# A change to a kernel

A Trainium2 kernel in Tile. Each change is traced through the code before it is run; then its result is given, and at the end why.

## The inputs

From the reference program:

~~~python
D_MODEL = 1024
BATCH = 1
SEQ = 1024
DEPTH = 1
N_META = 16
GLA_WIDTH = D_MODEL // 2
GLA_HEADS = 4
GLA_DV = GLA_WIDTH // GLA_HEADS
GLA_DK = GLA_DV // 2
GLA_QK = GLA_HEADS * GLA_DK
GATE_RANK = 16
GATE_NORM = 16.0
CHUNK = 64
SUB = 16
CONV_CH = D_MODEL - GLA_WIDTH
CONV_K = 3
D_FF = 4 * D_MODEL
EPS = 1e-6
PROJ_SIZES = (GLA_QK, GLA_QK, GLA_WIDTH, GLA_WIDTH, GATE_RANK, CONV_CH, CONV_CH, CONV_CH)
PROJ_WIDTH = 2 * GLA_QK + 2 * GLA_WIDTH + GATE_RANK + 3 * CONV_CH
_first_inputs = first_inputs
_narrow_inputs = first_inputs
HEAD_DIM = 64
W_FOX = (D_MODEL * 3 // 8) // HEAD_DIM * HEAD_DIM
N_HEADS_FOX = W_FOX // HEAD_DIM
CONV_CH_2 = D_MODEL // 4
W_DIL = D_MODEL - W_FOX - CONV_CH_2
N_HEADS_DIL = W_DIL // HEAD_DIM
DILATION_PAIRS = ((128, 1), (512, 4), (2048, 16))
CONV_K_2 = 31
FFN_CONV_K = 3
D_FF_2 = ((8 * D_MODEL // 3 + 127) // 128) * 128
Q_BLOCK = 128
OFF_QA = 0
OFF_KA = OFF_QA + W_FOX
OFF_VA = OFF_KA + W_FOX
OFF_FA = OFF_VA + W_FOX
def setup_inputs(seed=0):
    out = dict(first_inputs(seed))
    for name, value in second_inputs(seed + 1).items():
        if name != "x":
            out[name + "_2"] = value
    for name, value in third_inputs(seed + 2).items():
        if name != "x":
            out[name + "_3"] = value
    return out
def setup_inputs(seed=0):
    import zlib
    import numpy as np
    out = dict(_drawn_inputs(seed))
    spreads = {}
    factors = {'norm1_pre_3': 3.638, 'norm1_post_3': 3.91, 'b_pool_3': 3.636}
    for name, (base, spread) in spreads.items():
        noise = np.random.default_rng([zlib.crc32(name.encode()), seed]).standard_normal(out[name].shape)
        drawn = base * np.exp(spread * noise) if base else spread * noise
        out[name] = jnp.asarray(drawn.astype(out[name].dtype))
    for name, factor in factors.items():
        out[name] = (out[name] * factor).astype(out[name].dtype)
    return out
~~~

## The kernel

This version passes the check below. Parts that the changes do not touch are left out, as marked.

~~~python
from contextlib import ExitStack
import numpy as np
import concourse.bass as bass
import concourse.tile as tile
from concourse import mybir
F32 = mybir.dt.float32
F32R = mybir.dt.float32r
BF16 = mybir.dt.bfloat16
U8 = mybir.dt.uint8
AF = mybir.ActivationFunctionType
ALU = mybir.AluOpType
PSUM = bass.MemoryType.PSUM
# ... lines 13 to 16 left out
KT = 8
# ... lines 18 to 113 left out
class Stream:
# ... lines 115 to 124 left out
    def add(self, ap, n, phase, **kw):
        u = Unit(ap, n, phase, **kw)
        u.idx = len(self.seq)
        self.seq.append(u)
# ... lines 129 to 133 left out
        u.at = self.k.pe
        self.nd += 1
    def _split(self):
# ... lines 137 to 149 left out
        while self.nd <= self.ns:
# ... lines 151 to 164 left out
        while self.nd < min(self.ns + 2, len(self.seq)):
# ... lines 166 to 171 left out
    def get(self, u):
        while self.ns <= u.idx:
# ... lines 174 to 184 left out
class Kern:
    def __init__(self, tc, a, out):
        self.tc, self.nc, self.a, self.out = tc, tc.nc, a, out
        self.bgs = []
# ... lines 189 to 199 left out
    def pool(self, name, bufs=1, space=None, side="left"):
# ... lines 201 to 205 left out
        self.stacks.append(es)
# ... lines 207 to 209 left out
    def after(self, extra):
        return max(max(self.clk.values()) - self.pe, 0.0) + extra
# ... lines 212 to 239 left out
    def ps(self):
        self.mmps.append(self.mmps.pop(0))
        return self.mmps[-1].tile([P, 512], F32, tag="mm", name="mm")
    def ax(self):
        while self.axps[0] in self.held:
            self.axps.append(self.axps.pop(0))
        self.axps.append(self.axps.pop(0))
# ... lines 247 to 252 left out
    def hold(self):
        while sum(p not in self.held for p in self.axps) < 2:
# ... lines 255 to 257 left out
        self.held = {p: x for p, x in self.held.items() if x is not t}
    def flex(self, mm=0, ax=0, **other):
# ... lines 260 to 263 left out
        assert all(p in self.axps for p in self.held)
# ... lines 265 to 272 left out
        for i in range(ax):
            p, e = self.pool("flex_ax%d" % i, 1, PSUM)
            self.flex_es.insert(0, e)
            self.axps.append(p)
    def bg(self, gen):
        self.bgs.append(gen)
        self.due[gen] = 0.0
        return gen
    def fine(self, timed=True, force=False):
        for g in list(self.bgs):
# ... lines 283 to 286 left out
            if r is self:
                self.bgs.remove(g)
# ... lines 289 to 293 left out
    def wait(self, *gens):
        while any(g in self.bgs for g in gens) if gens else self.bgs:
# ... lines 296 to 304 left out
    def fm(self, u, ps, c0, c1, ks=range(KT), first=True, last=True):
# ... lines 306 to 329 left out
        for i, (c0, c1) in enumerate(chunks):
# ... lines 331 to 376 left out
    def acc(self):
        return self.ssp.tile([P, 1024], F32, tag="u", name="acc")
    def sq_add(self, acc, x, i, o=0, scale=1.0, eng=None):
        n = x.shape[-1]
        if i == 0 or i == KT - 1:
            d = o + 512 * (i > 0)
            self.act(acc[:, d:d + n], x, AF.Square, scale=scale)
        else:
            t = self.tp.tile([P, 512], F32, tag="t", name="sq")[:, :n]
            self.act(t, x, AF.Square, scale=scale)
            s = acc[:, o:o + n]
            self.tt(s, s, t, ALU.add, eng or self.nc.gpsimd)
    def acc_sums(self, ps, acc, o, n):
        self.col_sums(ps, acc[:, o:o + n], acc[:, 512 + o:512 + o + n])
    def norm_apply(self, part, rows, g, shift=None):
        half, c0, c1 = part
# ... lines 393 to 405 left out
        for k in range(KT):
            t = self.tp.tile([P, 512], F32, tag="t", name="nt")[:, :n]
            self.stt(t, self.X[half][:, k, o:o + n], g[:, k:k + 1], rows, ALU.mult, ALU.mult)
# ... lines 409 to 413 left out
    def norm_gen(self, part, acc, g, shift=None, first=2.0):
        half, c0, c1 = part
        n = c1 - c0
        yield self.after(first)
        ps = self.ax()
        self.acc_sums(ps, acc, c0 - half * 512, n)
        r = self.var_rstd(ps[:, :n // P], n // P, D)
        yield self.after(2.0)
        pb = yield from self.hold()
        self.row_bcast(r, pb, n // P)
        yield from self.norm_apply(part, pb[:, :n], g, shift)
        self.free(pb)
    def norm2_gen(self, part, a1, a2, g12, shift, g1):
        half, c0, c1 = part
        n, o = c1 - c0, c0 - half * 512
        yield self.after(2.0)
# ... lines 430 to 435 left out
        yield self.after(3.5)
        pb = yield from self.hold()
        self.row_bcast(r12, pb, n // P)
        yield from self.norm_apply(part, pb[:, :n], g12, shift)
# ... lines 440 to 443 left out
        else:
            yield from self.scale_x(half, g1)
            self.dma(self.out[:, :, c0:c1], self.X[half])
    def keep_x(self, half):
        c = half * 512
        for k in (0, 4):
            self.dma(self.xd[:, k:k + 4, c:c + 512], self.X[half][:, k:k + 4])
    def load_x(self, a=None):
        for half in (0, 1):
            c = half * 512
            for k in (0, 4):
                self.dma(self.X[half][:, k:k + 4], (self.xd if a is None else a)[:, k:k + 4, c:c + 512])
    def scale_x(self, half, g1, first=0.0):
        yield first
        pb = yield from self.hold()
        self.row_bcast(self.r1[half], pb)
        for k in range(KT):
            x = self.X[half][:, k]
# ... lines 462 to 466 left out
    def ada_unit(self, u):
        m = u.col
        acc = self.adap.tile([P, P], F32, tag="ada", name="ada")
        for k in range(KT):
            w = u.raw[:, k * P:(k + 1) * P]
            if k == 0:
                self.ts(acc, w, self.silc[:, 0:1], None, ALU.mult, ALU.bypass)
            else:
                self.stt(acc, w, self.silc[:, k:k + 1], acc, ALU.mult, ALU.add)
        self.ada_pend.append((m, acc, self.pe))
    def ada_flush(self, wait=8.0):
        while self.ada_pend and self.pe >= self.ada_pend[0][2] + wait:
            m, acc, _ = self.ada_pend.pop(0)
            ps = self.ax()
            self.mm(ps[:, 0:1], acc, self.ones[:, 0:1], True, True)
            self.tt(self.mod[:, m:m + 1], ps[:, 0:1], self.col("b_ada_3", m), ALU.add)
    CHUNKS = {"f1": [4] * 8, "f2": [4, 4, 4, 3, 3, 4], "f3": [4] * 8}
    PARTS = ((0, 0, 512), (1, 512, 768), (1, 768, 1024))
    def setup(self, blocks):
# ... lines 486 to 490 left out
        self.mod = self.cst.tile([P, 48], F32, name="mod")
        self.silc = self.cst.tile([P, 8], F32, name="silc")
        for n in ("g12", "gA", "gg", "g2", "gp"):
# ... lines 494 to 507 left out
        self.held = {}
# ... lines 509 to 511 left out
        self.norms = {}
# ... lines 513 to 528 left out
        def ffn(n, ph, up, down, per, with_ada=0):
            c = 0
            for m in self.CHUNKS[n]:
# ... lines 532 to 539 left out
                for i in range(m):
                    S.setdefault(n + "d", []).append(W.add(a[down][c + i], D, ph))
# ... lines 542 to 553 left out
        if 2 in blocks:
            view3("g2", "b2", "w2_g")
# ... lines 556 to 569 left out
    def open_x(self):
        xp, e1 = self.pool("xp", 1, None, "right")
        self.X = [xp.tile([P, KT, 512], F32, name="X%d" % h) for h in (0, 1)]
# ... lines 573 to 586 left out
    def open_ffn(self):
        gp, e = self.pool("gp", 1, None, "right")
        self.G = [gp.tile([P, 2, 4, 512], F32R, name="G%d" % h) for h in (0, 1)]
# ... lines 590 to 599 left out
    def proj(self, us, evac, tail, ks=range(KT), cut=0, need=None, limit=2):
# ... lines 601 to 606 left out
        self.norms = {}
        if cut:
            for m, _ in order[:4]:
                cut_ps.append(self.ps())
# ... lines 611 to 613 left out
        for i, (m, p) in enumerate(order):
            u = W.get(us[m])
            half, c0, c1 = part = self.PARTS[p]
# ... lines 617 to 628 left out
            evac(m, part, ps, got[p])
# ... lines 630 to 632 left out
            if got[p] == KT:
                self.norms[p] = self.bg(tail(part))
    def ffn(self, name, up, add, tail, quarters=False):
# ... lines 636 to 638 left out
        for n in self.CHUNKS[name]:
# ... lines 640 to 644 left out
            for part in self.PARTS if last and quarters else ((0, 0, 512), (1, 512, 1024)):
                half, c0, c1 = part
                g = slice(c0 - half * 512, c1 - half * 512)
                for m in range(KT):
# ... lines 649 to 659 left out
                    while m == 0 and self.unsummed:
                        self.fine(False, True)
                    add(m, part, ps, first, last)
                    W.tick()
                    self.step()
                if last:
                    self.unsummed = True
                    self.norms[half] = self.bg(tail(part))
    def up_relu2(self, mts, U):
        W = self.W
        def one(i, m, part):
            half, c0, c1 = part
# ... lines 672 to 683 left out
        if mts[0] == 0:
            for p, part in enumerate(self.PARTS):
                self.wait(self.norms[p])
                for i, m in enumerate(mts):
                    one(i, m, part)
            W.limit = 8
        else:
            for i, m in enumerate(mts):
                for part in ((0, 0, 512), (1, 512, 1024)):
                    one(i, m, part)
    def add_x(self, acc, scaled=False):
        rows = []
        def evac(m, part, ps, i):
            half, c0, c1 = part
            o = c0 - half * 512
            if i == 0 and o == 0:
                acc.append(self.acc())
                if scaled:
                    rows.append(self.hold_now())
                    self.row_bcast(self.r1[half], rows[half])
            x = self.X[half][:, m, o:o + c1 - c0]
# ... lines 705 to 709 left out
            self.sq_add(acc[half], x, i, o)
        return evac
    def add_ffn(self, a1, a2, g):
        def add(m, part, ps, first, last):
            half, c0, c1 = part
            o = c0 - half * 512
            x = self.X[half][:, m, o:o + c1 - c0]
            self.tt(x, x, ps, ALU.add)
            if last:
                if m == 0 and o == 0:
                    a1.append(self.acc())
                    a2.append(self.acc())
                self.sq_add(a1[half], x, m, o)
                self.sq_add(a2[half], x, m, o, g[:, m:m + 1], self.nc.vector)
# ... lines 724 to 755 left out
    def block1(self):
# ... lines 757 to 759 left out
        gp, gp_es = self.pool("gla")
        V = gp.tile([P, 9, 512], F32, name="V")
        q = gp.tile([P, 2, T], F32, name="q")
        kk = gp.tile([P, 2, T + NM], F32, name="kk")
        b = gp.tile([P, 2, T + NM], F32, name="b")
        dec = gp.tile([P, 2, 17], F32, name="dec")
        lvl = gp.tile([P, 7, P], U8, name="lvl")
# ... lines 767 to 795 left out
        def norms():
# ... lines 797 to 805 left out
        self.bg(norms())
# ... lines 807 to 812 left out
        for t in range(9):
            t0, n = t * P, (P if t < 8 else NM)
            while ready[0] <= (t if t < 2 else t // 2 + 1):
# ... lines 816 to 927 left out
        acc = []
        self.proj(S["o1"], self.add_x(acc),
                  lambda part: self.norm_gen(part, acc[part[0]], self.cols("norm_mlp_w")),
# ... lines 931 to 936 left out
        self.ffn("f1", self.up_relu2, self.add_ffn(a1, a2, g),
                 lambda part: self.norm2_gen(part, a1[part[0]], a2[part[0]], self.g12, None, g))
    def gla(self, V, q, kk, b, sg, dec, lvl):
# ... lines 940 to 981 left out
        def ahead():
            if todo and len(fs) < 2:
                fs.append(elem(*todo.pop(0)))
# ... lines 985 to 1001 left out
        for gi in range(4):
# ... lines 1003 to 1005 left out
            for par in range(2):
                t = gw.tile([P, 2, 2, P], F32, tag="A", name="At")
                nc.gpsimd.memset(t, 0.0)
                At.append(t)
# ... lines 1010 to 1037 left out
            for i in range(2):
# ... lines 1039 to 1047 left out
                for c in range(2):
# ... lines 1049 to 1053 left out
                    st.append(hs)
# ... lines 1055 to 1088 left out
    def block2(self):
# ... lines 1090 to 1112 left out
        def conv():
            for m in range(2):
                while done[0] <= m:
# ... lines 1116 to 1169 left out
        for half, (c0, c1) in enumerate(self.CH2):
            for j in range(4):
                u, m = W.get(S["g2"][j]), j // 2
# ... lines 1173 to 1187 left out
            if not half and 1 in self.norms:
                self.wait(self.norms[1])
# ... lines 1190 to 1207 left out
        def qk(u, i, scale, dst):
# ... lines 1209 to 1214 left out
            yield from self.feat(u, self.CH2, ev)
        def pair(i):
            yield from qk(S["qk2"][2 * i], i, 0.125, 0)
            yield from qk(S["qk2"][2 * i + 1], i, 1.0, 2)
# ... lines 1219 to 1260 left out
        def dense():
            yield from values(S["vb2"], 384, 1)
            for i in (3, 4, 5):
                yield from pair(i)
# ... lines 1265 to 1279 left out
        at = dict(qd=qd, vd=vd, augA=augA, augB=augB, yf=yf, identb=identb, fox=fox, dil=dil, sk=sk,
                  ep=ep, yp=yp)
# ... lines 1282 to 1292 left out
        for light in self.attention(at):
            i += light
            while nd < min(i * 0.25, 20):
# ... lines 1296 to 1312 left out
        acc = []
        self.proj(S["o2"], self.add_x(acc, True),
                  lambda part: self.norm_gen(part, acc[part[0]], self.cols("ln2_g_2")),
# ... lines 1316 to 1322 left out
        def tail(part):
            half = part[0]
            if half == 0:
                self.ada_flush(0)
                self.ts(self.gA, self.mod[:, 8:16], 1.0, 1.0, ALU.mult, ALU.add)
                self.tt(self.gA, self.gA, self.cols("norm1_pre_3"), ALU.mult)
                self.tt(self.g12, self.gA, g, ALU.mult)
            return self.norm2_gen(part, a1[half], a2[half], self.g12, self.mod[:, 0:8], g)
# ... lines 1331 to 1333 left out
    def up_conv(self, mts, U):
# ... lines 1335 to 1342 left out
        def conv(u, ps, c0=0, c1=T, y=None):
# ... lines 1344 to 1361 left out
        for j, m in enumerate(mts):
            if m == 0:
                p = [new(), new()]
                t = [None, None]
                for k, (_, c0, c1) in enumerate(self.PARTS):
                    self.wait(self.norms[k])
# ... lines 1368 to 1380 left out
    def wait_branch(self, half):
        while half not in self.branches or self.branches[half] in self.bgs:
            self.fine(False, True)
    def attention(self, at):
# ... lines 1385 to 1413 left out
        def scores(c, j):
# ... lines 1415 to 1434 left out
            nc.vector.tensor_reduce(out=c["mx"][:, col:col + 1], in_=ps, axis=mybir.AxisListType.X,
# ... lines 1436 to 1452 left out
        for kt in range(8):
            if kt < 4:
                ST += [(kt, kt * P, 512 - kt * P), (kt, 512, 512)]
            else:
                ST.append((kt, kt * P, T - kt * P))
        def probs(c, j):
# ... lines 1459 to 1475 left out
            c["e"].append(e)
        def probs2(c, j):
# ... lines 1478 to 1482 left out
            c["p"].append((ph, pl))
# ... lines 1484 to 1510 left out
        def divide(y, br, t, half):
            yield self.after(0.5)
# ... lines 1513 to 1521 left out
            yield self.after(1.5)
# ... lines 1523 to 1530 left out
        def branch(br, y, half):
# ... lines 1532 to 1538 left out
            yield self.after(0.8)
# ... lines 1540 to 1542 left out
            yield self.after(2.0)
# ... lines 1544 to 1600 left out
    def block3(self):
        nc, W, S, a = self.nc, self.W, self.S, self.a
        v, gp = nc.vector, nc.gpsimd
# ... lines 1604 to 1617 left out
        def consts():
# ... lines 1619 to 1623 left out
            for h in range(4):
                self.tt(ws[:, h], ws[:, h], tril, ALU.mult, gp)
            self.tt(self.gg, self.mod[:, 16:24], self.cols("norm1_post_3"), ALU.mult, gp)
            self.ts(self.g2, self.mod[:, 32:40], 1.0, 1.0, ALU.mult, ALU.add, gp)
            self.tt(self.g2, self.g2, self.cols("norm2_pre_3"), ALU.mult, gp)
            self.tt(self.gp, self.mod[:, 40:48], self.cols("norm2_post_3"), ALU.mult, gp)
        def norm_v(g):
# ... lines 1631 to 1634 left out
            for t in range(4 * g, 4 * g + 4):
# ... lines 1636 to 1638 left out
                self.tt(x, x, lnv[:, 0], ALU.mult, gp)
# ... lines 1640 to 1642 left out
        for t in range(8):
            if t == 4 and 1 in self.norms:
                self.wait(self.norms[1])
            ps = self.ps()
            self.tm(us, 512, t * P, t * P + P, [(ps, 0, 512)])
            if t == 7:
                for u in us:
                    W.done(u)
            self.act(vg[:, t], ps, AF.Gelu_apprx_tanh)
            v.bn_stats(out=s6[:, t], in_=vg[:, t])
            v.bn_aggr(out=mv[:, t], in_=s6[:, t])
            if t == 0:
                consts()
            if t % 4 == 3:
                self.bg(norm_v(t // 4))
            W.tick()
            self.step()
        self.close_x()
        zp, zp_es = self.pool("zb", 1, None, "right")
        zb = zp.tile([P, 4, T], F32, name="zb")
        wab = [zp.tile([P, T], F32, name="w%d" % i) for i in (0, 1)]
        wpl = zp.tile([P, 4, P], F32, name="wpl")
        rcn = zp.tile([P, 4, 16], F32, name="rcn")
        self.dma(wpl, a["w_pool"])
        self.dma(rcn, a["rcnt"])
        def pools():
            for g in range(4):
                while ready[0] <= g:
                    yield
                z, w, k = zb[:, g], 2 << g, 1
                src, (dst, oth) = z, wab
                while k < w:
                    self.tt(dst[:, k:], src[:, k:], src[:, :T - k], ALU.add, gp if k == 2 else None)
                    gp.tensor_copy(out=dst[:, :k], in_=src[:, :k])
                    src, dst, oth = dst, (oth if k == 1 else src), dst
                    k *= 2
                    yield
                self.tt(dst[:, :16], src[:, :16], rcn[:, g], ALU.mult, gp)
                self.tt(dst[:, :16], dst[:, :16], z[:, :16], ALU.subtract, gp)
                self.stt(dst[:, 16:], src[:, 16:], 1.0 / w, z[:, 16:], ALU.mult, ALU.subtract)
                yield
                yield
                for c0, c1 in self.CH2:
                    ps = self.ax()
                    self.mm(ps, wpl[:, g], dst[:, c0:c1], True, True)
                    self.ts(z[:, c0:c1], ps, self.col("b_pool_3", g), self.col("pool_scale_3", g),
                            ALU.add, ALU.mult)
                yield
        def spatial():
            for h in range(4):
                for g, (c0, c1) in enumerate(self.CH2):
                    while ready[1] <= 2 * h + g:
                        yield
                    ps = self.ax()
                    p3 = ps.rearrange("p (a b) -> p a b", b=P)
                    for c in range(4):
                        self.mm(p3[:, c], vg[:, g * 4 + c, h * P:(h + 1) * P], ws[:, h], True, True)
                    t = self.tp.tile([P, 512], F32, tag="t", name="sgt")
                    self.tt(t.rearrange("p (a b) -> p a b", b=P),
                            bsp[:, h, None, :].to_broadcast([P, 4, P]), p3, ALU.add)
                    y = u_[:, h, c0:c1]
                    self.tt(y, y, t, ALU.mult)
                    if h == 3:
                        self.split(self.Hh[:, 3, c0:c1], self.Hl[:, 3, c0:c1], y)
                        ready[2] = g + 1
                    yield
        ready = [0, 0, 0]
        pl = pools()
        self.bg(pl)
        for j in range(4):
            self.run_(self.feat(S["u3"][j], self.CH2,
                                lambda ps, c0, c1: self.act(zb[:, j, c0:c1], ps, AF.Copy)))
            ready[0] = j + 1
        sp = spatial()
        self.bg(sp)
        def ev(ps, c0, c1):
            self.act(u_[:, j, c0:c1], ps, AF.Gelu_apprx_tanh)
            if j == 3:
                self.wait(pl)
                for k in (4, 5, 6, 7, 0, 1, 2):
                    src = zb[:, k - 4, c0:c1] if k > 3 else u_[:, k, c0:c1]
                    self.split(self.Hh[:, k, c0:c1], self.Hl[:, k, c0:c1], src, gp if k % 2 else None)
            ready[1] += 1
        for j in range(4):
# ... lines 1727 to 1733 stand in the diff
        def evac(m, part, ps, i):
            half, c0, c1 = part
            o = c0 - half * 512
            if not M:
                self.wait(sp)
                for e in (bp_es, tp_es):
                    e.close()
                self.open_x()
                self.open_ring("o3", "f3")
                self.hp, e = self.pool("hp", 1, None, "right")
                self.ffn_es.insert(0, e)
                M.extend(self.hp.tile([P, KT, 512], F32, tag="h%d" % h, name="M%d" % h) for h in (0, 1))
                self.load_x()
                sx.extend(self.bg(self.scale_x(h, self.xg, 14.0 + 12.0 * h)) for h in (0, 1))
            if i == 0 and o == 0:
                acc.append(self.acc())
            x = M[half][:, m, o:o + c1 - c0]
            self.act(x, ps, AF.Copy)
            self.sq_add(acc[half], x, i, o)
        def post(part):
            half, c0, c1 = part
            n, o = c1 - c0, c0 - half * 512
            yield self.after(2.0)
            ps = self.ax()
# ... lines 1758 to 1764 stand in the diff
                if k < KT:
                    m = M[half][:, k, o:o + n]
                    self.stt(m, m, self.gg[:, k:k + 1], pb[:, :n], ALU.mult, ALU.mult)
                if 1 <= k <= KT:
# ... lines 1769 to 1778 stand in the diff
        self.G = [self.hp.tile([P, 2, 4, 512], F32R, tag="h%d" % h, name="G%d" % h) for h in (0, 1)]
        ac = []
        def add(m, part, ps, first, last):
            half, c0, c1 = part
            o = c0 - half * 512
            x = self.X[half][:, m, o:o + c1 - c0]
            if first:
                self.act(x, ps, AF.Copy)
            else:
                self.tt(x, x, ps, ALU.add)
            if last:
                if m == 0 and o == 0:
                    ac.append(self.acc())
                if m == 0 and not xr:
                    take_slots()
                self.sq_add(ac[half], x, m, o)
        xr = []
        def take_slots():
            ts = []
            for q in "AB":
                while W.free[q] and len(ts) < 8:
                    W.free[q] -= 1
                    for n in ("hi", "lo"):
                        t = W.pools[q].tile([P, UW], F32R, tag=n, name="xr").bitcast(F32)[:, :T]
                        t = t.rearrange("p (a b) -> p a b", b=512)
                        k = len(ts)
                        self.dma(t, self.xd[:, k:k + 2, 0:512])
                        ts.extend((t[:, 0], t[:, 1]))
            xr.append(ts)
        def tail(part):
            half, c0, c1 = part
            n, o = c1 - c0, c0 - half * 512
            self.unsummed = False
            if half and len(xr) < 2:
                t = self.hp.tile([P, KT, 512], F32, tag="h0", name="xr")
                self.dma(t, self.xd[:, :, 512:])
                xr.append([t[:, k] for k in range(KT)])
            yield self.after(1.0)
            ps = self.ax()
            self.acc_sums(ps, ac[half], o, n)
            r = self.var_rstd(ps[:, :n // P], n // P, D)
            yield self.after(2.0)
            pb = yield from self.hold()
            self.row_bcast(r, pb, n // P)
            for k in range(KT + 1):
                if k < KT:
                    f = self.X[half][:, k, o:o + n]
                    self.stt(f, f, self.gp[:, k:k + 1], pb[:, :n], ALU.mult, ALU.mult)
                if k:
                    f = self.X[half][:, k - 1, o:o + n]
                    x = xr[half][k - 1]
                    self.tt(f, f, x[:, o:o + n], ALU.add, gp if not half or k % 2 else None)
                    self.dma(self.out[:, k - 1, c0:c1], f)
                yield 1.2 * n / 512
            self.free(pb)
        self.ffn("f3", self.up_relu2, add, tail, quarters=True)
    def enter(self, g, shift=None):
        self.flex(mm=2, ax=2)
        self.open_x()
        for half in (0, 1):
            self.dma(self.X[half], self.a["xT"][:, :, half * 512:half * 512 + 512])
            acc = self.acc()
            for k in range(KT):
                self.sq_add(acc, self.X[half][:, k], k)
            self.bg(self.norm_gen((half, half * 512, half * 512 + 512), acc, g, shift))
            self.drain()
            self.keep_x(half)
            self.nc.vector.memset(self.r1[half], 1.0)
        self.xg = self.ones[:, 0:8]
    def run(self, blocks):
        with self.tc.manual_schedule():
            self.setup(blocks)
            if 1 in blocks:
                self.block1()
            else:
                self.load_consts()
                self.act(self.silc, self.cols("c_3"), AF.Silu)
                self.flex(mm=2, ax=2)
                self.adap, es = self.pool("adap0", 3)
                while self.W.seq[self.W.ns].kind != "w":
# ... lines 1859 to 1864 left out
                else:
                    self.ts(self.gA, self.mod[:, 8:16], 1.0, 1.0, ALU.mult, ALU.add)
                    self.tt(self.gA, self.gA, self.cols("norm1_pre_3"), ALU.mult)
                    self.enter(self.gA, self.mod[:, 0:8])
# ... lines 1869 to 1877 left out
def kernel(**inputs):
    import concourse.bacc as bacc
    from concourse.bass_utils import run_bass_kernel_spmd
# ... lines 1881 to 1891 left out
~~~

## The check

Each version is built for the chip and then run in the instruction-level simulator with its race detector on. The run must end, and the outputs must be finite and agree with the reference within bounds. A version can fail by a data race, a semaphore race, a deadlock, NaN or inf, wrong values, a read of memory that it has not written, or a refusal by the build. The simulator fills memory that was never written with NaN and refuses most reads of bytes that still belong to an earlier tile. Tile gives a tile its slot at its first write; tiles of one tag take their slots in the order in which the code first writes them, while other ready work may be reordered; a deadlock over slots is found when the kernel is built.

## Change 1, to the kernel above

~~~diff
--- before.py
+++ after.py
@@ -1727,7 +1727,7 @@
             self.run_(self.feat(S["u3"][4 + j], self.CH2, ev))
         zp_es.close()
         ks = (4, 5, 6, 7, 0, 1, 2, 3)
-        M, acc, sx = [], [], []
+        M, acc, sx, posted = [], [], [], []
         def need(half):
             while ready[2] <= half:
                 self.fine(False, True)
@@ -1758,7 +1758,10 @@
             self.acc_sums(ps, acc[half], o, n)
             r = self.var_rstd(ps[:, :n // P], n // P, D)
             self.wait(sx[half])
-            yield self.after(2.0)
+            yield self.after(1.8)
+            p = self.PARTS.index(part)
+            while p == 1 and self.norms[0] in self.bgs or p == 2 and 1 not in posted:
+                yield 0.3
             pb = yield from self.hold()
             self.row_bcast(r, pb, n // P)
             for k in range(KT + 2):
@@ -1769,10 +1772,13 @@
                     x = self.X[half][:, k - 1, o:o + n]
                     self.tt(x, x, M[half][:, k - 1, o:o + n], ALU.add, gp if k % 2 else None)
                 if k >= 2:
-                    self.sq_add(acc[half], self.X[half][:, k - 2, o:o + n], k - 2, o, 1.0, v)
+                    self.sq_add(acc[half], self.X[half][:, k - 2, o:o + n], k - 2, o, 1.0, gp if k % 2 == 0 else v)
                 yield 1.2 * n / 512
             self.free(pb)
-            yield from self.norm_gen(part, acc[half], self.g2, self.mod[:, 24:32])
+            posted.append(p)
+            while p == 1 and 2 not in posted:
+                yield 0.3
+            yield from self.norm_gen(part, acc[half], self.g2, self.mod[:, 24:32], 0.8)
             if c1 % 512 == 0:
                 self.keep_x(half)
         self.proj(S["o3"], evac, post, ks, 7, need, 4)
~~~

### Trace

1. The diff, by hunk.
 - Hunk 1 adds a Python list `posted`.
 - Hunk 2 changes a pacing value from 2.0 to 1.8. It adds `p = self.PARTS.index(part)` and a polling loop between `var_rstd` and `hold`.
 - Hunk 3 moves the square-accumulate for even `k` from VectorE to GpSimd. It touches `acc[half]` (tag "u") and the scratch tile "t".
 - Hunk 3 also appends to `posted`, makes part 1 wait for part 2, and passes `first=0.8` to `norm_gen`.
 - No new buffer, tag, PSUM bank or explicit semaphore appears.

2. Names. `proj` takes `part = self.PARTS[p]`, so `PARTS.index(part)` gives 0 for (0,0,512), 1 for (1,512,768) and 2 for (1,768,1024). `posted` is bound before `proj` runs. `p` is local to `post`, and the printed remainder of `post` uses no other lower-case `p`. These close.

3. Can `self.norms[0]` be missing when part 1 tests it? `proj` clears `self.norms`, then sets `self.norms[p] = self.bg(tail(part))` once `got[p] == KT`. The test is lazy: only `p == 1` evaluates it, and only after two yields and a wait. Part 0 must have completed first. The lines building `order` are left out; `up_relu2` consumes parts as 0, 1, 2, which agrees with part 0 being first. Could `ffn` replace `norms[0]` meanwhile? It does so only `if last`, long after `up_relu2` has waited on all three parts. Nothing printed makes the key absent.

4. Can the polling cycle? The edges are:
 - part 1's post body waits for part 0's generator to leave `bgs`;
 - part 2's post body waits for 1 in `posted`;
 - part 1's final norm waits for 2 in `posted`.

 Part 0 fails both conditions (`p == 1`, `p == 2`) and never polls. It runs post, `norm_gen` and `keep_x(0)`, ends, and `fine` removes it by `self.bgs.remove(g)`. Part 1 then runs its ten trips, k = 0..9, frees `pb` and appends 1. Part 2 runs and appends 2, and part 1 resumes. `posted` is appended before the wait, so there is no cycle.

5. Does a poller hold something the others need? Both new loops stand outside the `pb` interval: the first precedes `yield from self.hold()`, the second follows `self.free(pb)`. A held PSUM pool is therefore never retained while polling. `ps = self.ax()` is consumed by `var_rstd` before the polling, so that bank is not pinned either.

6. Could the foreground wait for part 1 before part 2 is registered? Between registrations the printed `evac` waits only for `sp`, and only while `M` is empty. `proj` returns after all three parts have reached KT, and the next waits, `self.wait(self.norms[p])` in `up_relu2`, come after that. While the foreground waits on `norms[1]`, `fine` drives every entry of `bgs`, part 2 included. Numeric yields such as 0.3 are used by other generators, and `yield 1.2 * n / 512` already has that form.

7. The statistic `r` lives across the new wait. Can its slot be taken? For part 1, `r` is written before polling and read in `row_bcast` after. In between, part 0's `norm_gen` may allocate one and part 2's post another, so about three can be alive. The body of `var_rstd` and its pool depth are left out. If the tag had two slots, the third first write could wait on a read traced later, which could be a slot deadlock. The earlier form already held `r` across `self.wait(sx[half])`, a yield of 2.0 and `hold`, with other generators running. No printed line fixes the count, so this stays a risk and not a finding.

8. Tag "h1": `M[1]` is shared with `G[1]`. `G[1]` is first written in `up_relu2` for part 1, after `self.wait(self.norms[1])`. Must part 2's reads of `M[1]` be in the program by then? Part 1's generator now ends only after `2 in posted`, which follows part 2's last `self.tt(x, x, M[half]...)`. Every `M[1]` read is therefore traced before the first `G[1]` write. For "h0", part 0's whole generator precedes its `G[0]` write. The new loop closes this order.

9. `keep_x(1)` runs at the end of part 2 and stores all 512 columns of `X[1]`, part 1's 256 included. Part 2 enters its body only after 1 is in `posted`, so part 1's adds into `X[1]` are already traced and Tile orders the DMA after them. The stored tensor is complete.

10. The GpSimd accumulate. For k = 2, `sq_add` has i = 0: one Square straight into `acc[:, o:o+n]`, engine argument unused. For k = 3, i = 1: Square into `t`, then an add on VectorE. For k = 4, i = 2: the add is on GpSimd. For k = 8, i = 6: GpSimd. For k = 9, i = 7: Square into `acc[:, 512+o:]`. Adds with i = 1..6 alternate V, G, V, G, V, G over one accumulator, and each is a read-modify-write that Tile orders by semaphore. The sum order is unchanged.

11. Is the operand legal on GpSimd? `acc` and `t` are fp32 SBUF tiles; `pb` and `ps` are not touched by this add. The Trainium skill's PSUM page bars GpSimd from PSUM, and no PSUM operand is present. Its SBUF page says GpSimd and two-input VectorE work contend by blocking on the shared port, which costs time only.

12. Old sums against new ones in `acc[1]`. Part 1 uses columns 0..255 and 512..767; part 2 uses 256..511 and 768..1023. Each part's `acc_sums` for the first norm is traced before its own overwriting Square at k = 2. The columns are disjoint between parts, so delaying one cannot corrupt the other. The final `norm_gen` reads after i = 7 is written.

13. The pacing values 1.8 and 0.8 only shift where generators interleave; data order remains with Tile's dependencies.

14. Weighing. The waits form a chain without a cycle, the engine move is legal, and the part order makes the `M`/`G` slot handover and `keep_x` well ordered. The riskiest new access is the late read of part 1's `r` in `row_bcast`, whose slot depth is not printed; next is the first write of `G[1]`, closed by `while p == 1 and 2 not in posted`. The forecast is a pass, with a slot deadlock as the main alternative.

Verdict before the run: it passes the check (chance of passing: 85 in 100).

### Result

The version passed the check.

## Why change 1 passed

A near version deadlocked:

~~~text
DeadlockException: Deadlock detected!
Tile G1_22055 (needed by I-22354, InstActivation from kernel.py::225) is waiting for a slot of tag 'h1' of pool 'hp' (bufs=1); all of that tag's slots are held by M1_21254.
If the tiles on a line above must be live at the same time, raise bufs= for their tag or give some of them another tag.
  line 1889, in kernel: with tile.TileContext(nc) as tc:
~~~

From that version to this one:

~~~diff
--- before.py
+++ after.py
@@ -1728,5 +1728,5 @@
         zp_es.close()
         ks = (4, 5, 6, 7, 0, 1, 2, 3)
-        M, acc, sx = [], [], []
+        M, acc, sx, posted = [], [], [], []
         def need(half):
             while ready[2] <= half:
@@ -1760,5 +1760,6 @@
             self.wait(sx[half])
             yield self.after(1.8)
-            while c0 and self.norms[c0 // 256 - 2] in self.bgs:
+            p = self.PARTS.index(part)
+            while p == 1 and self.norms[0] in self.bgs or p == 2 and 1 not in posted:
                 yield 0.3
             pb = yield from self.hold()
@@ -1775,4 +1776,7 @@
                 yield 1.2 * n / 512
             self.free(pb)
+            posted.append(p)
+            while p == 1 and 2 not in posted:
+                yield 0.3
             yield from self.norm_gen(part, acc[half], self.g2, self.mod[:, 24:32], 0.8)
             if c1 % 512 == 0:
~~~

The delicate place is the handover of tag `h1`. `M[1]` and `G[1]` share its single slot, as `tag="h%d" % h` shows; the message gives `bufs=1`. Two parts, 1 and 2, read `M[1]`, but `up_relu2` handles part 1 after waiting, of those two, for `self.norms[1]` alone.

In the near version `self.norms[c0 // 256 - 2]` gives index 0 for `c0` 512 and index 1 for 768. Part 2 therefore polled until part 1's whole generator, final norm included, had left `bgs`. The foreground's wait for `norms[1]` could end at that same point, with part 2's reads of `M[1]` not yet issued. The write to `G[1]` then came earlier in program order and waited for a slot that `M1_21254` kept for those later reads. The message names exactly this pair: `G1_22055` and `M1_21254`.

Here part 2 goes on to its `hold` and its loop once `1 in posted`, which is appended after part 1's loop and before its norm. `while p == 1 and 2 not in posted` keeps part 1's generator alive until part 2 has issued its last `self.tt(x, x, M[half]...)`. So every `M[1]` read precedes the first `G[1]` write. The deciding rule, that a slot is freed only after all accesses of the old tile, is borne out by the message.

On a chip. No chip run of this version is shown, and a pass in the simulator leaves that open.

The trace in hindsight. The forecast was right. Step 8 decided it: it found the shared tag `h1`, named part 2's late `M[1]` reads and said that part 1's generator ends only after `2 in posted`; step 14 quoted the closing line; step 4 showed that the mutual waits form no cycle. Step 3 rested on the left-out lines that build `order`. Step 7 left the slot depth of `r` open because `var_rstd` is not printed; the passing build settles that no slot deadlock arises from it. Step 6 inferred from partly printed lines that `proj` returns only after all three parts are registered.

To carry over. When a change makes one background generator wait for another, check that every read of a tile is still issued before the foreground first writes the tile that takes its single slot, since the foreground may wait for only one of the readers.
